# A change to a kernel

A Trainium2 kernel in raw Bass. Each change is traced through the code before it is run; then its result is given, and at the end why.

## The inputs

From the reference program:

~~~python
D_MODEL = 1024
BATCH = 1
SEQ = 2048
DEPTH = 1
DEC_BATCH = 1
DEC_SEQ = 64
PAST_LEN = 128
CHUNK = 64
EPS = 1e-6
NEG_INF = -1e30
MLA_HEADS = 8
MLA_NOPE = 64
MLA_ROPE = 32
MLA_V = 64
Q_LORA = 256
KV_LORA = 128
ROPE_BASE = 10000.0
MLA_SCALE = 1.0 / math.sqrt(MLA_NOPE + MLA_ROPE)
Q_BLOCK = 128
SWA_HEADS = 8
SWA_KV_HEADS = 2
SWA_GROUP = SWA_HEADS // SWA_KV_HEADS
SWA_HEAD_DIM = 64
WINDOW = 128
WIN_CHUNKS = WINDOW // CHUNK
SWA_SCALE = 1.0 / math.sqrt(SWA_HEAD_DIM)
N_BUCKETS = 32
MAX_DISTANCE = 128
D_FF = 2816
CONV_W = 3
MLA_WIDTH = MLA_HEADS * MLA_V
SWA_WIDTH = SWA_HEADS * SWA_HEAD_DIM
SWA_KV_WIDTH = SWA_KV_HEADS * SWA_HEAD_DIM
D_MIX = MLA_WIDTH + SWA_WIDTH
D_IN = Q_LORA + KV_LORA + MLA_ROPE + SWA_WIDTH + 2 * SWA_KV_WIDTH
IN_SPLIT_POINTS = (Q_LORA, Q_LORA + KV_LORA, Q_LORA + KV_LORA + MLA_ROPE,
                   Q_LORA + KV_LORA + MLA_ROPE + SWA_WIDTH,
                   Q_LORA + KV_LORA + MLA_ROPE + SWA_WIDTH + SWA_KV_WIDTH)
def setup_inputs(seed: int = 0) -> dict:
    key = jax.random.key(seed)
    ks = jax.random.split(key, 32)
    f32 = jnp.float32
    def nrm(k, shape, scale):
        return jax.random.normal(k, shape, f32) * scale
    def gain(k, n):
        return 1.0 + 0.05 * jax.random.normal(k, (DEPTH, n), f32)
    return {
        "x_prompt": nrm(ks[0], (BATCH, SEQ, D_MODEL), 1.0),
        "x_sample": nrm(ks[1], (DEC_BATCH, DEC_SEQ, D_MODEL), 1.0),
        "cache_mla_ckv": nrm(ks[2], (DEPTH, DEC_BATCH, PAST_LEN, KV_LORA), 1.0),
        "cache_mla_kpe": nrm(ks[3], (DEPTH, DEC_BATCH, PAST_LEN, MLA_ROPE), 1.0),
        "cache_swa_k": nrm(ks[4], (DEPTH, DEC_BATCH, WINDOW, SWA_KV_HEADS, SWA_HEAD_DIM), 1.0),
        "cache_swa_v": nrm(ks[5], (DEPTH, DEC_BATCH, WINDOW, SWA_KV_HEADS, SWA_HEAD_DIM), 1.0),
        "state_ffn_conv": nrm(ks[6], (DEPTH, DEC_BATCH, CONV_W - 1, 2 * D_FF), 1.0),
        "rel_bias": nrm(ks[7], (N_BUCKETS, SWA_HEADS), 0.2),
        "g_attn_pre": gain(ks[8], D_MODEL),
        "g_attn_post": gain(ks[9], D_MODEL),
        "g_ffn_pre": gain(ks[10], D_MODEL),
        "g_ffn_post": gain(ks[11], D_MODEL),
        "w_in": nrm(ks[12], (DEPTH, D_MODEL, D_IN), D_MODEL ** -0.5),
        "g_q": gain(ks[13], Q_LORA),
        "w_uq": nrm(ks[14], (DEPTH, Q_LORA, MLA_HEADS * (MLA_NOPE + MLA_ROPE)), Q_LORA ** -0.5),
        "g_kv": gain(ks[15], KV_LORA),
        "w_ukv": nrm(ks[16], (DEPTH, KV_LORA, MLA_HEADS * (MLA_NOPE + MLA_V)), KV_LORA ** -0.5),
        "swa_sinks": nrm(ks[17], (DEPTH, SWA_HEADS), 0.5),
        "w_out": nrm(ks[18], (DEPTH, D_MIX, D_MODEL), D_MIX ** -0.5),
        "w_up": nrm(ks[19], (DEPTH, D_MODEL, 2 * D_FF), D_MODEL ** -0.5),
        "conv_w": nrm(ks[20], (DEPTH, CONV_W, 2 * D_FF), CONV_W ** -0.5),
        "conv_b": nrm(ks[21], (DEPTH, 2 * D_FF), 0.01),
        "w_down": nrm(ks[22], (DEPTH, D_FF, D_MODEL), D_FF ** -0.5),
    }
def setup_inputs(seed=0):
    import zlib
    import numpy as np
    out = dict(_drawn_inputs(seed))
    spreads = {}
    factors = {'swa_sinks': 8.0, 'conv_b': 6.622}
    for name, (base, spread) in spreads.items():
        noise = np.random.default_rng([zlib.crc32(name.encode()), seed]).standard_normal(out[name].shape)
        drawn = base * np.exp(spread * noise) if base else spread * noise
        out[name] = __import__('jax').numpy.asarray(drawn.astype(out[name].dtype))
    for name, factor in factors.items():
        out[name] = (out[name] * factor).astype(out[name].dtype)
    return out
~~~

## The kernel

This version passes the check below. Parts that the changes do not touch are left out, as marked.

~~~python
from contextlib import ExitStack
import concourse.bass as bass
from concourse import mybir
ALU = mybir.AluOpType
ACT = mybir.ActivationFunctionType
F32 = mybir.dt.float32
F32R = mybir.dt.float32r
AX_X = mybir.AxisListType.X
P = 128
D_MODEL = 1024
SEQ = 2048
DEC = 64
PAST = 128
CHUNK = 64
EPS = 1e-6
NEG = -1e30
HEADS = 8
# ... lines 18 to 24 left out
SWA_DIM = 64
SWA_SCALE = 1.0 / SWA_DIM ** 0.5
SWA_GROUP = 4
WINDOW = 128
# ... lines 29 to 42 left out
def project_inputs(nc, d):
    with ExitStack() as ctx:
        def sb(name, shape, dt=F32):
            return ctx.enter_context(nc.sbuf_tensor(name, shape, dt))
        def sem(name):
            return ctx.enter_context(nc.semaphore(name))
        SLOTS = 4
        RAWS = 3
        RING = 4
# ... lines 52 to 88 left out
        acc = ctx.enter_context(nc.psum_tensor("pi_acc", [P, 2, 512], F32))
        st = ctx.enter_context(nc.psum_tensor("pi_st", [P, 2, 512], F32))
        ex = ctx.enter_context(nc.psum_tensor("pi_ex", [P, 4, 512], F32))
# ... lines 92 to 153 left out
        after = [[0, 1], [2, 3], [4], [5, 6], [7], [8, 9], [10, 11], [12, 13], [], []]
# ... lines 155 to 178 left out
        def _(sp):
# ... lines 180 to 244 left out
            def keep(b, e):
                kind, i = item(b, e)
                _, slot, _ = place(b, e)
                rows, n = width(b, e)
# ... lines 249 to 259 left out
                if kind in ("value", "old value"):
                    sp.dma_start(d["vt_scr"][c0 + i * rows:c0 + (i + 1) * rows],
                                 ring[0:rows, slot, 0, 0:n].bitcast(F32)).then_inc(ring_out[slot], 16)
                else:
                    sp.dma_start(to, ring[0:rows, slot, :, 0:n].bitcast(F32)).then_inc(ring_out[slot], 16)
# ... lines 265 to 319 left out
        def _(act):
# ... lines 321 to 327 left out
            def first_w_hi(half):
                part = slice(half * KD // 2, (half + 1) * KD // 2)
# ... lines 330 to 339 left out
            def root(kind, b, n, width):
# ... lines 341 to 343 left out
                act.activation(rms[:, min(kind, 1), 0:n], st[:, min(kind, 1), 0:n], ACT.Sqrt, bias=eps_col[:, 0:1],
# ... lines 345 to 352 left out
            def split_high(b, e):
                kind, i = item(b, e)
                _, slot, uses = place(b, e)
                rows, n = width(b, e)
# ... lines 357 to 366 left out
                else:
                    act.wait_ge(ex_done, bank(b, e) + 1)
                    src = ex[0:rows, bank(b, e) % 4, 0:n]
                act.activation(ring[0:rows, slot, 0, 0:n], src, ACT.Copy).then_inc(ring_hi, 1)
# ... lines 371 to 438 left out
        def _(dve):
            def first_w_lo(half):
                part = slice(half * KD // 2, (half + 1) * KD // 2)
# ... lines 442 to 463 left out
            def split_low(b, e):
                kind, i = item(b, e)
                _, slot, uses = place(b, e)
                rows, n = width(b, e)
                if kind in ("value", "old value"):
# ... lines 469 to 471 left out
                    dve.tensor_copy(ring[0:rows, slot, 0, 0:n].bitcast(F32),
                                    ex[0:rows, bank(b, e) % 4, 0:n]).then_inc(ex_free, 1)
# ... lines 474 to 491 left out
                dve.tensor_tensor(ring[0:rows, slot, 1, 0:n], ex[0:rows, bank(b, e) % 4, 0:n],
                                  ring[0:rows, slot, 0, 0:n].bitcast(F32), ALU.subtract).then_inc(ex_free, 1)
# ... lines 494 to 518 left out
            for b in range(BLOCKS):
                col, n = cols(b)
                last, par = b == BLOCKS - 1, b % 2
                def product_times_rstd(j, out, sem_, rows=slice(0, P)):
                    dve.wait_ge(chunk_done, IN_TILES * b + j + 1)
                    dve.tensor_tensor(out, acc[rows, j % 2, 0:n], rstd[rows, 0, 0:n], ALU.mult).then_inc(sem_, 1)
                for j in range(IN_TILES):
# ... lines 526 to 544 left out
                    if j == 3:
# ... lines 546 to 548 left out
                        product_times_rstd(3, kp[64:P, 0, 0:n], kp_made, slice(64, P))
# ... lines 550 to 591 left out
        def _(pe):
            pe.wait_ge(made, 3)
            def total(kind, parts, n):
                for m, part in enumerate(parts):
                    mm = pe.matmul(st[:, min(kind, 1), 0:n], ones[:], part, start=(m == 0), stop=(m == len(parts) - 1))
                mm.then_inc(summed[kind], 1)
# ... lines 598 to 601 left out
            def from_queries(out, at, step, n):
                for m in range(2):
                    mm = three(out, wx_hi[:, at + step * m], wx_lo[:, at + step * m], lat_hi[:, m, 0:n],
                               lat_lo[:, m, 0:n], m == 0, m == 1)
                return mm
            def expand(b, e):
                kind, i = item(b, e)
                rows, n = width(b, e)
# ... lines 610 to 616 left out
                for part in range(2 if kind == "rope" else 1):
                    if at + part >= 4:
                        pe.wait_ge(ex_free, at + part - 3)
                    out = ex[0:rows, (at + part) % 4, 0:n]
                    if kind == "nope":
                        mm = from_queries(out, i, 4, n)
                    elif kind == "rope":
                        mm = from_queries(out, 8 + 4 * part + i, 2, n)
                    elif kind == "key":
                        mm = three(out, wx_hi[:, 16 + i], wx_lo[:, 16 + i], lat_hi[:, 2, 0:n], lat_lo[:, 2, 0:n])
                    elif kind == "old key":
                        mm = three(out, wx_hi[:, 16 + i], wx_lo[:, 16 + i], old_hi[:], old_lo[:])
                    else:
                        vw_hi = wx_hi[:, 20:24].rearrange("p a c -> p (a c)")
                        vw_lo = wx_lo[:, 20:24].rearrange("p a c -> p (a c)")
                        if kind == "value":
                            c = slice(i * rows, (i + 1) * rows)
                            mm = three(out, lat_hi[:, 2, c], lat_lo[:, 2, c], vw_hi, vw_lo)
                        else:
                            mm = three(out, old_hi[:], old_lo[:], vw_hi, vw_lo)
                    mm.then_inc(ex_done, 1)
            for b in range(BLOCKS):
                n, par = cols(b)[1], b % 2
                for j in range(IN_TILES):
# ... lines 641 to 646 left out
                    for k in range(KD):
# ... lines 648 to 651 left out
                        for m, (w, x) in enumerate(((w_hi, x_hi), (w_hi, x_lo), (w_lo, x_hi))):
                            mm = pe.matmul(acc[:, g, 0:n], w[:, s, k], x[:, par, k, 0:n],
                                           start=(k == 0 and m == 0), stop=(k == KD - 1 and m == 2))
                        if k == KD - 1:
                            mm.then_inc(chunk_done, 1)
                        if t == 0:
                            pe.wait_ge(first_sq, k + 1)
                            mm = pe.matmul(st[:, 0, 0:n], ones[:], sq[:, k % 2, 0:n], start=(k == 0), stop=(k == KD - 1))
                            mm.then_inc(first_summed if k < KD - 1 else summed[0], 1)
                    if t == 2:
                        pe.wait_ge(rel_in, 32)
                        for h in range(HEADS):
                            mm = pe.matmul(ex[0:CHUNK, h // 2, h % 2 * 2 * P:(h % 2 + 1) * 2 * P],
                                           rel[:, h * CHUNK:(h + 1) * CHUNK], onehot, start=True, stop=True)
                            if h % 2:
                                mm.then_inc(rel_done, 1)
# ... lines 668 to 682 left out
def window_attention(nc, d, ahead):
    with ExitStack() as ctx:
        def sb(name, shape, dt=F32):
            return ctx.enter_context(nc.sbuf_tensor(name, shape, dt))
        def sem(name):
            return ctx.enter_context(nc.semaphore(name))
        W2 = 2 * WINDOW
        ident = ahead["ident"]
        bias = sb("wa_bias", [P, 2, HEADS, W2])
        neg_sink = sb("wa_neg_sink", [P, HEADS])
        sink = sb("wa_sink", [P, HEADS])
        q_t = sb("wa_q", [P, 2, 4, P])
        k_t = sb("wa_k", [P, 2, W2])
# ... lines 696 to 699 left out
        prob = sb("wa_prob", [P, 2, HEADS, W2])
# ... lines 701 to 710 left out
        sc = ctx.enter_context(nc.psum_tensor("wa_sc", [P, 4, 2, W2], F32))
        tr = ctx.enter_context(nc.psum_tensor("wa_tr", [P, 2, 4, P], F32))
        ov = ctx.enter_context(nc.psum_tensor("wa_ov", [P, HEADS, SWA_DIM], F32))
        tt = ctx.enter_context(nc.psum_tensor("wa_tt", [P, 4, P], F32))
# ... lines 715 to 723 left out
        sc_done = sem("wa_sc_done")
        biased = sem("wa_biased")
# ... lines 726 to 742 left out
        def walk(eng, front, back, tail, back_first=False):
            def step(t, p, n):
                if not back_first:
                    front(t, p, n)
                back(t - 1, 1 - p, P)
                if back_first:
                    front(t, p, n)
            front(0, 0, P)
            step(1, 1, P)
            def two_steps(i):
                step(2 * i, 0, P)
                tail(2 * i - 2, 0, P)
                step(2 * i + 1, 1, P)
                tail(2 * i - 1, 1, P)
            with eng.Fori(1, NT // 2 - 1) as i:
                two_steps(i)
            two_steps(NT // 2 - 1)
            step(NT, 0, DEC)
            tail(NT - 2, 0, P)
            back(NT, 0, DEC)
            tail(NT - 1, 1, P)
            tail(NT, 0, DEC)
        def nth(t, p):
            return (t - p) // 2 + 1
        @block.sync
        def _(sp):
            def load(t, p, n):
                if not (isinstance(t, int) and t < 2):
                    sp.wait_ge(sc_done, 4 * t - 4)
                    sp.wait_ge(v_turned, t - 1)
                if n == P:
                    sp.dma_start(q_t[:, p], d["q_all"][:, :, bass.ds(t * P, P)]).then_inc(qkv_in[p], 16)
                    sp.dma_start(k_t[:, p], d["k_scr"][:, bass.ds(t * P, W2)]).then_inc(qkv_in[p], 16)
                    sp.dma_start(v_t[:, p], d["v_scr"][:, bass.ds(t * P, P)]).then_inc(qkv_in[p], 16)
                else:
                    sp.dma_start(q_t[:, p, :, 0:n], d["q_all"][:, :, SEQ:TOK]).then_inc(qkv_in[p], 16)
                    sp.dma_start(k_t[:, p, 0:WINDOW], d["cache_k"]).then_inc(qkv_in[p], 16)
                    sp.dma_start(k_t[:, p, WINDOW:WINDOW + DEC],
                                 d["k_scr"][:, WINDOW + SEQ:WINDOW + TOK]).then_inc(qkv_in[p], 16)
                    sp.dma_start(v_t[:, p, 0:n], d["v_scr"][:, SEQ:TOK]).then_inc(qkv_in[p], 16)
            load(0, 0, P)
            sp.dma_start(bias[:, 0], d["bias_far"]).then_inc(bias_in[0], 16)
            sp.dma_start(ident[:], d["identity"]).then_inc(const_in, 16)
            sp.dma_start(sink[:], d["sinks"]).then_inc(const_in, 16)
            load(1, 1, P)
            sp.dma_start(bias[:, 1], d["bias_far"]).then_inc(bias_in[1], 16)
            sp.dma_start(v_cache[:], d["cache_v"]).then_inc(vcache_in, 16)
            for g in range(2):
                sp.dma_start(ahead["k"][64:96, g].bitcast(F32), d["kpe_scr"]).then_inc(ahead["in"], 16)
            sp.wait_ge(rows_set, 1)
            load_head(sp, d, ahead, 0, 0)
            def store(t, p, n):
                sp.wait_ge(out_copied, t + 3)
                cols = bass.ds(t * P, P) if n == P else slice(SEQ, TOK)
                sp.dma_start(d["att_swa"][:, :, cols], outT[:, p, :, 0:n]).then_inc(att_out[p], 16)
            def nothing(t, p, n):
                pass
            def front(t, p, n):
                if isinstance(t, int) and t == NT - 1:
                    load(NT, 0, DEC)
                elif not (isinstance(t, int) and (t == 0 or t == NT)):
                    load(t + 1, 1 - p, P)
            sp.sem_inc(att_out[0], 16)
            sp.sem_inc(att_out[1], 16)
            walk(sp, front, nothing, store)
            sp.wait_ge(att_out[0], 16 * (NT // 2 + 2))
            sp.wait_ge(att_out[1], 16 * (NT // 2 + 1))
        @block.gpsimd
        def _(pool):
            pool.memset(v[:, 1], 0.0).then_inc(v_set, 1)
            for g in range(2):
                pool.memset(ahead["v"][:, g, :, V_DIM * (1 - g):V_DIM * (2 - g)], 1.0).then_inc(rows_set, 1)
                pool.wait_ge(rows_set, g + 1)
            pool.memset(ahead["q"][96:97, :, 1].bitcast(F32), 0.0).then_inc(rows_set, 1)
            pool.memset(ahead["k"][96:97, :, 1].bitcast(F32), 0.0).then_inc(rows_set, 1)
            pool.memset(ahead["k"][96:97, :, 0].bitcast(F32), 1.0).then_inc(rows_set, 1)
        @block.tensor
        def _(pe):
            pe.wait_ge(v_set, 1)
            def front(t, p, n):
# ... lines 823 to 835 stand in the diff
            def turn_v(t, p, n):
                if not (isinstance(t, int) and t == 0):
                    pe.wait_ge(out_copied, t)
                    pe.wait_ge(v_copied, t)
                if not isinstance(t, int) or t > 0:
                    pe.wait_ge(qkv_in[p], 48 * nth(t, p) if n == P else 48 * (NT // 2) + 64)
                pe.transpose(tt[0:n, 0, :], v_t[:, p, 0:n], ident[:]).then_inc(v_turned, 1)
            def back(t, p, n):
                keys = (P, P if n == P else DEC)
                for g in range(4):
                    pe.wait_ge(exp_done, 8 * t + 2 * g + 2)
                    pe.wait_ge(tr_copied, 4 * t + g + 1)
                    for m in range(4):
                        half = m % 2
                        mm = pe.transpose(tr[0:keys[half], g % 2, m, 0:n],
                                          prob[0:n, p, 2 * g + m // 2, half * P:half * P + keys[half]],
                                          ident[0:n, 0:n])
                    mm.then_inc(tr_done, 1)
                    if g >= 1:
                        values(t, p, n, keys, g - 1)
                values(t, p, n, keys, 3)
                if n == P:
                    turn_v(t + 1, 1 - p, P if not (isinstance(t, int) and t == NT - 1) else DEC)
            def values(t, p, n, keys, g):
                pe.wait_ge(tr_copied, 4 * t + g + 3)
                if g == 0:
                    pe.wait_ge(normed, t + 1)
                    pe.wait_ge(v_copied, t + 1)
                    if n == DEC:
                        pe.wait_ge(vcache_in, 16)
                for m in range(4):
                    h, half = 2 * g + m // 2, m % 2
                    kv = h // SWA_GROUP * SWA_DIM
                    src = ((v[:, 1 - p], v[:, p]) if n == P else (v_cache, v_new))[half]
                    mm = pe.matmul(ov[0:n, h], probT[0:keys[half], g, m, 0:n],
                                   src[0:keys[half], kv:kv + SWA_DIM], start=(half == 0), stop=(half == 1))
                if g == 3:
                    mm.then_inc(ov_done, 1)
            def tail(t, p, n):
                pe.wait_ge(normed, t + 2)
                pe.wait_ge(v_copied, NT + 1 if isinstance(t, int) and t > NT - 2 else t + 3)
                pe.wait_ge(out_copied, t + 2)
                for m in range(4):
                    mm = pe.transpose(tt[:, m, 0:n], out[0:n, p, 2 * m:2 * m + 2].rearrange("p a b -> p (a b)"),
                                      ident[0:n, 0:n])
                mm.then_inc(out_turned, 1)
            walk(pe, front, back, tail)
        @block.scalar
        def _(act):
            act.sem_inc(tr_copied, 2)
            act.sem_inc(out_copied, 2)
            def front(t, p, n):
                keys = W2 if n == P else WINDOW + DEC
                act.wait_ge(neg_done, t + 1)
                for h in range(HEADS):
                    act.activation(prob[0:n, p, h, 0:keys], prob[0:n, p, h, 0:keys], ACT.Exp,
                                   bias=neg_top[0:n, p, h:h + 1], accum_out=total[0:n, p, h:h + 1]).then_inc(exp_done, 1)
                act.wait_ge(off_done, t + 1)
                act.activation(sink_exp[0:n, p], sink_off[0:n, p], ACT.Exp).then_inc(sink_done, 1)
                if isinstance(t, int) and t == 0:
                    keep_v(t, p, n)
            def keep_v(t, p, n):
                act.wait_ge(v_turned, t + 1)
                act.activation((v[:, p] if n == P else v_new)[0:n], tt[0:n, 0, :], ACT.Copy).then_inc(v_copied, 1)
            def back(t, p, n):
                for g in range(4):
                    act.wait_ge(tr_done, 4 * t + g + 1)
                    act.activation(probT[:, g], tr[:, g % 2], ACT.Copy).then_inc(tr_copied, 1)
                if n == P:
                    keep_v(t + 1, 1 - p, P if not (isinstance(t, int) and t == NT - 1) else DEC)
            def tail(t, p, n):
                act.wait_ge(out_turned, t + 1)
                act.wait_ge(att_out[p], 16 * nth(t, p))
                act.activation(outT[:, p, :, 0:n], tt[:, :, 0:n], ACT.Copy).then_inc(out_copied, 1)
            walk(act, front, back, tail, back_first=True)
        @block.vector
        def _(dve):
            dve.sem_inc(biased, 4)
            dve.sem_inc(normed, 1)
            dve.wait_ge(bias_in[0], 16)
            dve.memset(bias[:, 0, :, 0:WINDOW], NEG).then_inc(hidden, 1)
            dve.wait_ge(const_in, 32)
            dve.tensor_scalar(neg_sink[:], sink[:], -1.0, None, ALU.mult).then_inc(hidden, 1)
            dve.wait_ge(hidden, 2)
            def front(t, p, n):
# ... lines 921 to 928 stand in the diff
                    dve.wait_ge(bias_in[1], 16)
                    dve.tensor_copy(bias[:, 0, :, 0:WINDOW], bias[:, 1, :, 0:WINDOW]).then_inc(shown, 1)
                    dve.wait_ge(shown, 1)
                dve.tensor_reduce(top[0:n, p], prob[0:n, p, :, 0:keys], AX_X, ALU.max).then_inc(top_done, 1)
                dve.wait_ge(top_done, t + 1)
                dve.scalar_tensor_tensor(out=neg_top[0:n, p], in0=top[0:n, p], scalar=-1.0, in1=neg_sink[0:n],
                                         op0=ALU.mult, op1=ALU.min).then_inc(neg_done, 1)
                dve.wait_ge(neg_done, t + 1)
                dve.tensor_tensor(sink_off[0:n, p], sink[0:n], neg_top[0:n, p], ALU.add).then_inc(off_done, 1)
            def back(t, p, n):
                dve.wait_ge(exp_done, 8 * t + 8)
                dve.wait_ge(sink_done, t + 1)
                dve.tensor_tensor(den[0:n, p], total[0:n, p], sink_exp[0:n, p], ALU.add).then_inc(den_done, 1)
                dve.wait_ge(den_done, t + 1)
                dve.reciprocal(rec[0:n, p], den[0:n, p]).then_inc(rec_done, 1)
                dve.wait_ge(rec_done, t + 1)
                dve.wait_ge(ov_done, t + 1)
                dve.tensor_tensor(out[0:n, p], ov[0:n],
                                  rec[0:n, p].rearrange("p (h o) -> p h o", o=1).broadcast_to([n, HEADS, SWA_DIM]),
                                  ALU.mult).then_inc(normed, 1)
            def tail(t, p, n):
                pass
            walk(dve, front, back, tail)
def latent_attention(nc, d, ahead, mix):
    with ExitStack() as ctx:
        def sb(name, shape, dt=F32):
            return ctx.enter_context(nc.sbuf_tensor(name, shape, dt))
        def sem(name):
            return ctx.enter_context(nc.semaphore(name))
        def psum(name, shape):
            return ctx.enter_context(nc.psum_tensor(name, shape, F32))
        UQ = 512
        QT = UQ // P
        KR = NOPE + ROPE + 1
        VT = V_TILES
        LOW = -3.0e38
        LAG = 3
        RING = 4
        ORDER = (0, 4, 1, 2, 3)
        ident, q, k, v = (ahead[x] for x in ("ident", "q", "k", "v"))
        head_in = ahead["head_in"]
        zeros = sb("la_zeros", [P, CHUNK])
        part = sb("la_part", [P, 2, QT, 6])
        top = sb("la_top", [P, 2, QT])
        prob = sb("la_prob", [P, RING, UQ])
        raw = sb("la_raw", [P, len(ORDER), UQ])
        rec = sb("la_rec", [P, UQ])
        att = sb("la_att", [P, 2, UQ])
        sx = psum("la_sx", [P, 2, 512])
        sc = psum("la_sc", [P, 3, 512])
        ov = psum("la_ov", [P, 2, 512])
        mt = psum("la_mt", [P, 512])
        prep = sem("la_prep")
        sx_done = sem("la_sx_done")
        sx_free = sem("la_sx_free")
        top_done = sem("la_top_done")
        mt_done = sem("la_mt_done")
        row_set = sem("la_row_set")
        sc_done = sem("la_sc_done")
        exp_done = sem("la_exp_done")
        masked = sem("la_masked")
        pv_done = sem("la_pv_done")
        ov_kept = sem("la_ov_kept")
        rec_done = sem("la_rec_done")
        normed = sem("la_normed")
        att_out = [sem("la_att_out0"), sem("la_att_out1")]
        block = ctx.enter_context(nc.Block())
        def cols(u):
            return (u * UQ, UQ) if u < 4 else (SEQ, DEC)
        def key_tiles(u):
            if u == 4:
                return [(TOK, PAST, VT - 1, 0, False), (SEQ, DEC, VT - 2, 0, False)]
            return [(t * P, P, t, max(0, t - QT * u) * P, t >= QT * u) for t in range(QT * u + QT)]
        def max_chunks(u):
            if u == 4:
                return [(0, DEC, SEQ, DEC + PAST, 1, False)]
            return [(i, P, c * UQ, UQ if c < u else (i + 1) * P, c + 1, c == u)
                    for i in range(QT) for c in range(u + 1)]
        tiles = [(pos, m) for pos, u in enumerate(ORDER) for m in range(len(key_tiles(u)))]
        chunks = [(pos, m) for pos, u in enumerate(ORDER) for m in range(len(max_chunks(u)))]
# ... lines 1009 to 1037 left out
        def out_rows(p):
            return slice(p * V_DIM, (p + 1) * V_DIM)
# ... lines 1040 to 1042 left out
        def walk(eng, prologue, step, tail):
            prologue()
            def pair(i, last):
# ... lines 1046 to 1048 left out
            pair(0, False)
            with eng.Fori(1, HEADS // 2 - 1) as i:
                pair(i, False)
            pair(HEADS // 2 - 1, True)
# ... lines 1053 to 1097 left out
        def _(pool):
# ... lines 1099 to 1102 left out
            def step(i, p, s, more):
                if s in diagonal:
# ... lines 1105 to 1107 left out
                    pool.tensor_tensor(prob[CHUNK:P, (NKT * p + s) % RING, off:off + CHUNK], zeros[CHUNK:P],
# ... lines 1109 to 1111 left out
        def _(pe):
            pe.wait_ge(prep, 3)
            def max_chunk(i, p, pos, m):
                t, rows, c0, n, slot, diag = max_chunks(ORDER[pos])[m]
# ... lines 1116 to 1121 left out
                pe.matmul(sx[0:rows, (NCH * p + first_chunk[pos] + m) % 2, 0:n], q[0:96, p, 0, q0:q0 + rows],
                          k[0:96, p, 0, c0:c0 + n], start=True, stop=True).then_inc(sx_done, 1)
            def max_row(i, p, pos):
# ... lines 1125 to 1127 left out
                for t in range(QT if ORDER[pos] < 4 else 1):
                    mm = pe.transpose(mt[0:1, t * P:(t + 1) * P], top[:, (5 * p + pos) % 2, t:t + 1], ident[:])
                mm.then_inc(mt_done, 1)
            def score_tile(i, p, s):
                pos, m = tiles[s]
                u = ORDER[pos]
                c0, keys, _, off, _ = key_tiles(u)[m]
# ... lines 1135 to 1138 left out
                out = sc[0:keys, s % 3, off:n]
                for term, (a, b) in enumerate(((0, 0), (0, 1), (1, 0))):
                    mm = pe.matmul(out, k[0:KR, p, a, c0:c0 + keys], q[0:KR, p, b, n0 + off:n0 + n],
                                   start=(term == 0), stop=(term == 2))
                mm.then_inc(sc_done, 1)
            def value_tile(i, p, s):
                pos, m = tiles[s]
                u = ORDER[pos]
                _, keys, vt, off, diag = key_tiles(u)[m]
# ... lines 1148 to 1154 left out
                pe.matmul(ov[:, (5 * p + pos) % 2, off:n], v[0:keys, p, vt], prob[0:keys, (NKT * p + s) % RING, off:n],
# ... lines 1156 to 1180 left out
        def _(act):
# ... lines 1182 to 1186 left out
            def exp_tile(i, p, s):
                pos, m = tiles[s]
                _, keys, _, off, _ = key_tiles(ORDER[pos])[m]
                n = cols(ORDER[pos])[1]
                x = tile_no(i, p, s)
                act.wait_ge(sc_done, x + 1)
                ge(act, pv_done, x - RING + 1)
                act.activation(prob[0:keys, (NKT * p + s) % RING, off:n], sc[0:keys, s % 3, off:n], ACT.Exp,
# ... lines 1195 to 1229 left out
        def _(dve):
            dve.wait_ge(prep, 3)
            def maximum(i, p, pos, m):
                par = (5 * p + pos) % 2
                t, rows, _, n, slot, diag = max_chunks(ORDER[pos])[m]
# ... lines 1235 to 1238 left out
                op = dve.tensor_reduce(part[0:rows, par, t, slot:slot + 1], sx[0:rows, bank, 0:seen], AX_X, ALU.max)
# ... lines 1240 to 1242 left out
            def maxima(i, p, pos):
                par, u = (5 * p + pos) % 2, ORDER[pos]
                dve.wait_ge(sx_free, chunk_no(i, p, pos, len(max_chunks(u)) - 1) + 1)
                rows, count, slots = (P, QT, u + 2) if u < 4 else (DEC, 1, 2)
                dve.tensor_reduce(top[0:rows, par, 0:count], part[0:rows, par, 0:count, 0:slots], AX_X,
                                  ALU.max).then_inc(top_done, 1)
            def invert(i, p, pos, t, n_parts):
# ... lines 1250 to 1253 left out
                span = slice(t * P, min(n, (t + 1) * P))
# ... lines 1255 to 1294 left out
def mix_and_ffn(nc, d, mix):
    with ExitStack() as ctx:
        def sb(name, shape, dt=F32):
            return ctx.enter_context(nc.sbuf_tensor(name, shape, dt))
        def sem(name):
            return ctx.enter_context(nc.semaphore(name))
# ... lines 1301 to 1323 left out
        acc = ctx.enter_context(nc.psum_tensor("mf_acc", [P, 2, 512], F32))
        st = ctx.enter_context(nc.psum_tensor("mf_st", [P, 512], F32))
# ... lines 1326 to 1378 left out
        def walk(eng, do):
# ... lines 1380 to 1382 left out
            def out_projection(B, chunk, tile, square, norm, nxt_last):
                def pair(i, nxt):
# ... lines 1385 to 1388 left out
                pair(0, ("out", 1))
                with eng.Fori(1, KD // 2 - 1) as i:
                    pair(i, ("out", i + 1))
                pair(KD // 2 - 1, nxt_last)
            def up_projection(B, prev):
                def pair(j, nxt, hook=None):
# ... lines 1395 to 1413 left out
                pair(0, ("up", 1), "norm")
                with eng.Fori(1, KD + 1) as j:
                    pair(j, ("up", j + 1))
                    if prev:
                        call("final_tile", prev, j - 1)
                with eng.Fori(KD + 1, KD + 4) as j:
                    pair(j, ("up", j + 1))
                if prev:
                    call("store_y", prev)
                with eng.Fori(KD + 4, KD + 8) as j:
                    pair(j, ("up", j + 1))
                if B.next:
                    call("load_next", B, prev)
                with eng.Fori(KD + 8, KF - 1) as j:
                    pair(j, ("up", j + 1))
                pair(KF - 1, ("out", 0) if B.next and not B.early else ("down", 0), "att")
# ... lines 1430 to 1586 left out
        def _(pe):
            def chunk(g, c, t, rhs_hi, rhs_lo, n, count, first, last, wait_k=None):
# ... lines 1589 to 1591 left out
                for k in range(count):
                    if wait_k:
                        wait_k(k)
                    for m, (w, x) in enumerate(((w_hi, rhs_hi), (w_hi, rhs_lo), (w_lo, rhs_hi))):
                        mm = pe.matmul(acc[:, t_bank[0], 0:n], w[:, g, k], x[:, k, 0:n],
                                       start=(first and k == 0 and m == 0), stop=(last and k == count - 1 and m == 2))
                mm.then_inc(chunk_done, 1)
# ... lines 1599 to 1614 left out
            def down_mm(B, i, dd, half, c, t):
# ... lines 1616 to 1618 left out
                part = slice(half * HALF, (half + 1) * HALF)
# ... lines 1620 to 1629 left out
        def _(act):
# ... lines 1631 to 1668 left out
            def invert(kind, idx, n):
                act.wait_ge(summed, idx + 1)
                act.activation(rms[:, 0:n], st[:, 0:n], ACT.Sqrt, bias=eps_col[:, 0:1],
# ... lines 1672 to 1806 left out
def load_head(sp, d, ahead, i, g):
# ... lines 1808 to 1810 left out
    half = slice(V_DIM * g, V_DIM * (g + 1))
# ... lines 1812 to 1820 left out
def encoder_layer(nc, d):
# ... lines 1822 to 1826 left out
    with ExitStack() as ctx:
# ... lines 1828 to 1835 left out
        with ExitStack() as inner:
            ahead = {"in": inner.enter_context(nc.semaphore("ahead_in")),
                     "head_in": [inner.enter_context(nc.semaphore(f"ahead_head_in{g}")) for g in range(2)]}
# ... lines 1839 to 1866 left out
def kernel(x_prompt, x_sample, cache_mla_ckv, cache_mla_kpe, cache_swa_k, cache_swa_v, state_ffn_conv, rel_bias,
# ... lines 1868 to 1945 left out
    def rows(a, width):
# ... lines 1947 to 1951 left out
    return (y[:SEQ][None], y[SEQ:][None],
            rows(got["ckv"][:, :SEQ], KV_LORA), rows(got["kpe"][:, :SEQ], ROPE),
            kv(got["swa_k_p"]), kv(got["swa_v_p"]), conv(got["conv_p"]),
            rows(got["ckv"][:, SEQ:], KV_LORA), rows(got["kpe"][:, SEQ:], ROPE),
            kv(got["swa_k_s"]), kv(got["swa_v_s"]), conv(got["conv_s"]))
~~~

## The check

Each version is built for the chip and then run in the instruction-level simulator with its race detector on. The run must end, and the outputs must be finite and agree with the reference within bounds. A version can fail by a data race, a semaphore race, a deadlock, NaN or inf, wrong values, a read of memory that it has not written, or a refusal by the build. The simulator fills memory that was never written with NaN and refuses most reads of bytes that still belong to an earlier tile.

## Change 1, to the kernel above

~~~diff
--- before.py
+++ after.py
@@ -823,13 +823,14 @@
                 keys = W2 if n == P else WINDOW + DEC
                 pe.wait_ge(qkv_in[p], 48 * nth(t, p) if n == P else 48 * (NT // 2) + 64)
                 for q in range(4):
-                    pe.wait_ge(biased, 4 * t + q + 1)
+                    if q % 2 == 0:
+                        pe.wait_ge(biased, 4 * t + q + 2)
                     for e in range(2):
-                        h = 2 * q + e
-                        rows = slice(0, 64) if h < SWA_GROUP else slice(64, P)
-                        mm = pe.matmul(sc[0:n, q, e, 0:keys], q_t[rows, p, h % 4, 0:n], k_t[rows, p, 0:keys],
-                                       start=True, stop=True)
-                    mm.then_inc(sc_done, 1)
+                        rows = slice(64 * e, 64 * e + 64)
+                        mm = pe.matmul(sc[0:n, q // 2 * 2 + e, q % 2, 0:keys], q_t[rows, p, q, 0:n],
+                                       k_t[rows, p, 0:keys], start=True, stop=True)
+                        if q % 2:
+                            mm.then_inc(sc_done, 1)
                 if isinstance(t, int) and t == 0:
                     pe.wait_ge(const_in, 32)
                     turn_v(t, p, n)
@@ -921,8 +922,9 @@
                 keys = W2 if n == P else WINDOW + DEC
                 for q in range(4):
                     dve.wait_ge(sc_done, 4 * t + q + 1)
-                    dve.scalar_tensor_tensor(out=prob[0:n, p, 2 * q:2 * q + 2, 0:keys], in0=sc[0:n, q, :, 0:keys],
-                                             scalar=SWA_SCALE, in1=bias[0:n, p, 2 * q:2 * q + 2, 0:keys],
+                    h = q % 2 * SWA_GROUP + q // 2 * 2
+                    dve.scalar_tensor_tensor(out=prob[0:n, p, h:h + 2, 0:keys], in0=sc[0:n, q, :, 0:keys],
+                                             scalar=SWA_SCALE, in1=bias[0:n, p, h:h + 2, 0:keys],
                                              op0=ALU.mult, op1=ALU.add).then_inc(biased, 1)
                 dve.wait_ge(biased, 4 * t + 8)
                 if isinstance(t, int) and t == 0:
~~~

### Trace

1. The hunks, in order.
- PE `front`, wait: `pe.wait_ge(biased, 4 * t + q + 1)` for every q becomes `4 * t + q + 2`, taken only for q = 0 and 2.
- PE `front`, matmul: the row half becomes `slice(64 * e, 64 * e + 64)`, the q_t index becomes `q`, and the output becomes `sc[0:n, q // 2 * 2 + e, q % 2, 0:keys]`. `sc` takes four banks.
- PE `front`, increment: `sc_done` goes up on each matmul with odd q, where it went up once per q after both e.
- DVE `front`: a new `h = q % 2 * SWA_GROUP + q // 2 * 2` selects the heads of `prob` and `bias`; `in0` is still `sc[0:n, q, :, 0:keys]`.

2. Which head does each matmul compute? The old code used `h = 2 * q + e`, rows 0:64 for h < 4 and 64:128 otherwise, with q_t index `h % 4`. So rows half e with index q is head 4e + q. The new loop visits:
- q=0: e=0 head 0 to bank 0 slot 0; e=1 head 4 to bank 1 slot 0.
- q=1: e=0 head 1 to bank 0 slot 1; e=1 head 5 to bank 1 slot 1.
- q=2: head 2 to bank 2 slot 0; head 6 to bank 3 slot 0.
- q=3: head 3 to bank 2 slot 1; head 7 to bank 3 slot 1.
All eight heads appear once and all eight (bank, slot) pairs are filled. k_t takes the same rows half, which is the key head h // 4 = e, as before.

3. Does the DVE read the banks under the right heads? With SWA_GROUP = 4, h is 0, 4, 2, 6 for q = 0, 1, 2, 3. Bank 0 holds heads 0,1; bank 1 holds 4,5; bank 2 holds 2,3; bank 3 holds 6,7. The slice `h:h + 2` gives the same pairs for both `prob` and `bias`. The largest is 6:8, inside HEADS = 8. `prob` therefore keeps its head order, and `exp_tile`-style readers here (`prob[0:n, p, h, 0:keys]` on ACT, `2 * g + m // 2` on PE) need no change.

4. Does each `sc_done` value mean the bank that the DVE reads? Increments within tile t come in this order: q=1,e=0 gives 4t+1; q=1,e=1 gives 4t+2; q=3,e=0 gives 4t+3; q=3,e=1 gives 4t+4. They finish banks 0, 1, 2, 3 in that order. The DVE waits `4 * t + q + 1` and reads bank q. The first matmul of each bank (even q) carries no increment, so its data rests on the later one finishing after it. The two use different instructions with another row tile between them; the Trainium skill's TensorE page states that matmuls start and end in program order even when packed in row tiles. The order therefore holds. The count per tile is still 4.

5. Other readers of `sc_done`: SP waits `4 * t - 4` before loading tile t over the buffers of tile t-2. For t=2 that is 4, all of tile 0; its last increment is on the final matmul, head 7. For the decode load, t = NT, it is 4·NT - 4, all of tile NT-2. Both match the unchanged total.

6. Could PE overwrite a bank that the DVE still reads? `dve.sem_inc(biased, 4)` starts the count at 4, and each tile adds 4 in bank order. Bank q of tile t-1 is read when biased is 4 + 4(t-1) + q + 1 = 4t + q + 1.
- q=0 waits 4t+2: banks 0 and 1 of t-1 are read. The matmuls of q=0 and q=1 write just those two.
- q=2 waits 4t+4: banks 2 and 3 are read, and q=2, q=3 write just those.
At t=0 the waits are 2 and 4, both met by the seed. At t=5 they are 22 and 24, against 24 after tile 4. At t=NT they are 4NT+2 and 4NT+4, where 4NT+4 is the count after tile NT-1. The dropped waits for odd q are covered by the stronger even ones.

7. Does the stronger wait close a cycle? PE in `front(t)` needs DVE `front(t-1)` finished through bank 3. That needs only `sc_done` up to 4t, given by PE `front(t-1)`, already issued. The DVE's own order is `front(t-1)`, `back(t-2)`, `front(t)`. PE's `back(t-2)` precedes `front(t)`, so the DVE is not held by something behind the wait. The later wait `biased, 4 * t + 8` on the DVE is its own count, 4 + 4(t+1). No cycle.

8. PSUM collisions between row tiles: e=0 and e=1 matmuls now alternate, so rows 0:64 and 64:128 may run together. The skill's PSUM page says two TensorE writes of different row tiles of one tiling mode into one bank and quadrant collide. The bank is `q // 2 * 2 + e`, so rows half 0 writes only banks 0 and 2, half 1 only 1 and 3. Each bank is 2 × 256 × 4 = 2048 bytes. Concurrent tiles never share one, in this tile or the next.

9. Does `start=True` on slot 1 damage slot 0? It clears written bits of the bank, not data, and each slot is a single matmul with `stop=True`; nothing accumulates afterwards. Slot 0 stays readable.

10. A cross-engine collision inside a tile: after 4t+1 the DVE reads bank 0 while PE may still write banks 1, 2, 3. Bank 0 is not written again before the 4(t+1)+2 wait. It is safe.

11. Is `prob[p]` written too early over tile t-2's readers? The DVE's first write needs 4t+1, which PE raises after issuing, in order, the transposes of `back(t-2)`; by the same program-order statement those have ended. ACT's exponentials of t-2 are covered by `dve.wait_ge(exp_done, 8 * t + 8)` in `back`.

12. Decode tile: n = 64, keys = 192; the outputs start at column 0 or 256, both inside the bank, and DVE reads `0:192` of both slots, all written. The operands for DVE are one PSUM input and one SBUF input, as the rule of at most one PSUM tensor requires. Matmul widths stay at most 256 columns.

13. Weighing. The riskiest access is the interleaved row-tile writing of `sc`; `q // 2 * 2 + e` keeps the row tiles in separate banks and `4 * t + q + 2` covers both banks of a pair. Head mapping, counts and tile boundaries agree. No fault was found, so the forecast is that the version passes.

Verdict before the run: it passes the check (chance of passing: 95 in 100).

### Result

The version passed the check. It also gave the right result on a Trainium2 chip.

## Why change 1 passed

A near version failed with a data race:

~~~text
PsumBankConflict: PSUM bank conflict (core 0): PE WRITE(wa_sc) and the earlier PE WRITE(wa_sc) both use PSUM bank 0, partitions 0-31, and nothing orders them: the earlier instruction is PE instruction #1611 and engine PE is only synchronized with PE instructions through #1610. PSUM collision: two Tensor Engine matmuls from different row tiles (stationary operands at SBUF partitions 0 and 64, tiling mode 64x128) write the same PSUM bank quadrant (partitions 0-127 and 0-127) without ordering. The PE array runs different row tiles of one tiling mode concurrently; on trn2 this is NRT error 1004 (PSUM_COLLISION) at 4 or more fp32 columns per matmul and silently wrong sums at 1-2 columns.
[cut]
~~~

From that version to this one:

~~~diff
--- before.py
+++ after.py
@@ -824,10 +824,12 @@
                 pe.wait_ge(qkv_in[p], 48 * nth(t, p) if n == P else 48 * (NT // 2) + 64)
                 for q in range(4):
-                    pe.wait_ge(biased, 4 * t + q + 1)
+                    if q % 2 == 0:
+                        pe.wait_ge(biased, 4 * t + q + 2)
                     for e in range(2):
                         rows = slice(64 * e, 64 * e + 64)
-                        mm = pe.matmul(sc[0:n, q, e, 0:keys], q_t[rows, p, q, 0:n], k_t[rows, p, 0:keys],
-                                       start=True, stop=True)
-                    mm.then_inc(sc_done, 1)
+                        mm = pe.matmul(sc[0:n, q // 2 * 2 + e, q % 2, 0:keys], q_t[rows, p, q, 0:n],
+                                       k_t[rows, p, 0:keys], start=True, stop=True)
+                        if q % 2:
+                            mm.then_inc(sc_done, 1)
                 if isinstance(t, int) and t == 0:
                     pe.wait_ge(const_in, 32)
@@ -921,7 +923,7 @@
                 for q in range(4):
                     dve.wait_ge(sc_done, 4 * t + q + 1)
-                    pair = slice(q, q + SWA_GROUP + 1, SWA_GROUP)
-                    dve.scalar_tensor_tensor(out=prob[0:n, p, pair, 0:keys], in0=sc[0:n, q, :, 0:keys],
-                                             scalar=SWA_SCALE, in1=bias[0:n, p, pair, 0:keys],
+                    h = q % 2 * SWA_GROUP + q // 2 * 2
+                    dve.scalar_tensor_tensor(out=prob[0:n, p, h:h + 2, 0:keys], in0=sc[0:n, q, :, 0:keys],
+                                             scalar=SWA_SCALE, in1=bias[0:n, p, h:h + 2, 0:keys],
                                              op0=ALU.mult, op1=ALU.add).then_inc(biased, 1)
                 dve.wait_ge(biased, 4 * t + 8)
~~~

The place most easily broken is the interleaving of the two row tiles. `rows = slice(64 * e, 64 * e + 64)` makes successive matmuls start at partitions 0 and 64, so they may run together in the array. The line that keeps this legal is the output `sc[0:n, q // 2 * 2 + e, q % 2, 0:keys]`: each `sc` bank is 2 × 256 × 4 = 2048 bytes, half 0 writes only banks 0 and 2, and half 1 only banks 1 and 3.

The near version wrote `sc[0:n, q, e, 0:keys]` with the same `rows`, so both halves of one q went to one bank. The message reports it for `wa_sc`, bank 0: row tiles at partitions 0 and 64, the earlier being PE instruction #1611, while PE is only synchronized through #1610. The pair is likely e=0 and e=1 of an early q = 0.

The deciding rule is on the skill's PSUM page and in the message: two TensorE writes from different row tiles of one tiling mode may not share a bank and quadrant unordered. In-order completion does not lift it. The kernel before was protected by `h = 2 * q + e`, which kept both matmuls of a bank in one half.

As a bank now fills over two q, `biased, 4 * t + q + 2` waits for both banks of a pair, and `if q % 2` signals only a bank's second write.

The trace in hindsight. The forecast was right. Step 8 decided it: it named the row-tile collision and showed that half 0 writes banks 0 and 2, half 1 banks 1 and 3. Recounted: increments 4t+1 to 4t+4 finish banks 0 to 3 in order; waits 4t+2 and 4t+4 match the counts after the earlier tile's reads of banks 1 and 3; at t=5, 22 and 24 against 24 after tile 4. The pass agrees with steps 6 and 7 on ordering and deadlock. The chip run gave the right result, which bears on steps 4 and 8. No step leaned on left-out lines.

To carry over. When a change makes successive matmuls alternate between row tiles (operands at partitions 0 and 64), check that their outputs fall in different PSUM banks. If a bank then fills over several loop trips, recount its free wait and its done increment.
